# A change to a kernel

A Trainium2 kernel in Tile. Each change is traced through the code before it is run; then its result is given, and at the end why.

## The inputs

From the reference program:

~~~python
D_MODEL = 2048
BATCH = 1
SEQ = 512
DEPTH = 1
D_MIX = D_MODEL
N_MIXERS = 4
MIX_W = D_MIX // N_MIXERS
IN_COLS = 6 * MIX_W
S5_GROUP_CH = 16
S5_GROUPS = MIX_W // S5_GROUP_CH
S5_STATE = 64
CONV_WIDTH = 31
LRU_HEADS = 8
LRU_HEAD_DIM = MIX_W // LRU_HEADS
LRU_CONV_WIDTH = 4
LRU_C = 8.0
POOL_WINDOWS = (2, 4, 8, 16)
POOL_GROUP_W = MIX_W // len(POOL_WINDOWS)
FFN_DIM = 5504
FFN_CONV_WIDTH = 3
EPS = 1e-6
kernel_name = "hybrid_parallel_s5_conformer_rglru_pool"
_first_inputs = setup_inputs
_narrow_inputs = setup_inputs
~~~

The reference program's inputs, by name, type and shape:

~~~text
x: float32 [1, 512, 2048]
norm_mix_g: float32 [1, 2048]
w_in: float32 [1, 2048, 3072]
s5_lam_re: float32 [1, 32, 64]
s5_lam_im: float32 [1, 32, 64]
s5_log_step: float32 [1, 32]
s5_b_re: float32 [1, 32, 64, 16]
s5_b_im: float32 [1, 32, 64, 16]
s5_c_re: float32 [1, 32, 16, 64]
s5_c_im: float32 [1, 32, 16, 64]
s5_d: float32 [1, 512]
s5_w_glu: float32 [1, 512, 512]
s5_b_glu: float32 [1, 512]
cv_w_dw: float32 [1, 31, 512]
cv_b_dw: float32 [1, 512]
cv_ln_g: float32 [1, 512]
cv_ln_b: float32 [1, 512]
cv_w_pw: float32 [1, 512, 512]
cv_b_pw: float32 [1, 512]
lru_w_conv: float32 [1, 4, 512]
lru_b_conv: float32 [1, 512]
lru_w_r: float32 [1, 8, 64, 64]
lru_b_r: float32 [1, 512]
lru_w_i: float32 [1, 8, 64, 64]
lru_b_i: float32 [1, 512]
lru_lam: float32 [1, 512]
pool_w: float32 [1, 4, 128, 128]
pool_scale: float32 [1, 512]
w_out: float32 [1, 2048, 2048]
norm_ffn_g: float32 [1, 2048]
ffn_w_up: float32 [1, 2048, 11008]
ffn_w_dw: float32 [1, 3, 5504]
ffn_b_dw: float32 [1, 5504]
ffn_w_down: float32 [1, 5504, 2048]
norm_final_g: float32 [2048]
~~~

## The kernel

This version passes the check below. Parts that the changes do not touch are left out, as marked.

~~~python
import numpy as np
import concourse.bacc as _bacc
import concourse.bass as bass
import concourse.tile as tile
from concourse import mybir
from concourse.bass_utils import run_bass_kernel_spmd as _run
F32 = mybir.dt.float32
F32R = mybir.dt.float32r
I32 = mybir.dt.int32
AF = mybir.ActivationFunctionType
ALU = mybir.AluOpType
ADD, SUB, MUL = ALU.add, ALU.subtract, ALU.mult
P = 128
D = 2048
S = 512
KT = D // P
MW = 512
FFN = 5504
NF = FFN // P
EPS = 1e-6
CW = 31
PACK = [
# ... lines 23 to 27 left out
OFF = {}
# ... lines 29 to 32 left out
NPACK = _o
NS = 272
MAGIC = 12582912.0
HALF1 = 22
class Kernel:
    def __init__(self, tc, a, out):
        self.tc, self.nc, self.a, self.out = tc, tc.nc, a, out
        self.gens = []
    def prm(self, name, i=0, n=1):
        o, _ = OFF[name]
        return self.par[:, o + i:o + i + n]
    def tt(self, out, x, y, op, eng=None):
        (eng or self.nc.vector).tensor_tensor(out, x, y, op=op)
    def stt(self, out, x, s, y, op0, op1):
        self.nc.vector.scalar_tensor_tensor(out, x, s, y, op0=op0, op1=op1)
    def ts(self, out, x, s0, s1, op0, op1=None, eng=None):
        eng = eng or self.nc.vector
        if op1 is None:
            eng.tensor_scalar(out, x, s0, None, op0=op0)
        else:
            eng.tensor_scalar(out, x, s0, s1, op0=op0, op1=op1)
    def act(self, out, x, f, scale=1.0, bias=0.0):
        self.nc.scalar.activation(out, x, f, scale=scale, bias=bias)
    def tmp(self, tag, w=512, dt=F32, pool=None):
        self.nt += 1
        return (pool or self.tp).tile([P, w], dt, tag=tag, name=f"{tag}_{self.nt}")
    def at(self, i, dt=F32R):
        self.nt += 1
        return self.ap.tile([P, S], dt, tag=f"A{i}", name=f"A{i}_{self.nt}")
    def mt(self, i, dt=F32):
        self.nt += 1
        return self.mp.tile([P, S], dt, tag=f"M{i}", name=f"M{i}_{self.nt}")
    def pa(self, w=512):
        self.nt += 1
        return self.psA.tile([P, w], F32, tag="a", name=f"pa{self.nt}")
    def pb(self, w=512):
        self.nt += 1
        return self.psB.tile([P, w], F32, tag="b", name=f"pb{self.nt}")
    def mm(self, ps, l, r, start, stop):
        self.nc.tensor.matmul(ps, lhsT=l, rhs=r, start=start, stop=stop)
    def mm3(self, ps, lh, ll, rh, rl, start, stop):
        self.mm(ps, lh, rh, start, False)
        self.mm(ps, lh, rl, False, False)
        self.mm(ps, ll, rh, False, stop)
    def split_to(self, hi, lo, src, scale=None):
        if scale is None:
            self.nc.scalar.copy(hi, src)
            self.tt(lo, src, hi.bitcast(F32), SUB)
        else:
            self.act(hi, src, AF.Copy, scale=scale)
            self.stt(lo, src, scale, hi.bitcast(F32), MUL, SUB)
    def split(self, src, tag):
        hi, lo = self.tmp(tag + "h", dt=F32R), self.tmp(tag + "l", dt=F32R)
        self.split_to(hi, lo, src)
        return hi, lo
    def plan(self, srcs):
        self.srcs, self.staged, self.used = srcs, {}, 0
    def stage_upto(self, n):
        n = min(n, len(self.srcs))
        while len(self.staged) < n:
            i = len(self.staged)
            with self.tc.high_priority(self.hp):
                raw = self.wp.tile([P, 1024], F32, tag="raw", name=f"raw{i}")
                src = self.srcs[i]
                dst = raw if src.ndim == 2 else raw.rearrange("p (k c)->p k c", k=src.shape[1])
                hi = self.wp.tile([P, 1024], F32R, tag="hi", name=f"hi{i}")
                lo = self.wp.tile([P, 1024], F32R, tag="lo", name=f"lo{i}")
                if i == 0:
                    for k in range(2):
                        c = slice(512 * k, 512 * k + 512)
                        self.nc.sync.dma_start(raw[:, c], src[:, k])
                        self.split_to(hi[:, c], lo[:, c], raw[:, c])
                else:
                    self.nc.sync.dma_start(dst, src)
                    self.split_to(hi, lo, raw)
            self.staged[i] = (hi, lo)
    def chunk(self):
        self.stage_upto(self.used + 2)
        c = self.staged[self.used]
        self.used += 1
        return c
    def add(self, gen, weight):
        self.gens.append((gen, weight))
    def pump(self, budget):
        idle = 0
        while budget > 0 and self.gens and idle < len(self.gens):
            g, w = self.gens.pop(0)
            self.gens.append((g, w))
            try:
                for n in range(w):
                    cost = next(g)
                    if cost is None:
                        idle += 1
                        break
                    idle = 0
                    budget -= cost
            except StopIteration:
                self.gens.pop()
                idle = 0
    def finish(self, gen):
        self.gens = [(g, w) for g, w in self.gens if g is not gen]
        for _ in gen:
            pass
    def rstd_bc(self, acc, n, dst):
        nc = self.nc
        ps = self.pb()
        for t in range(4):
            self.mm(ps[:, t:t + 1], acc[:, t * P:(t + 1) * P], self.ones[:, 0:1], True, True)
        r = self.tmp("tiny", 16, pool=self.cp)
        v, s, y, w = r[:, 0:4], r[:, 4:8], r[:, 8:12], r[:, 12:16]
        self.ts(v, ps[:, 0:4], 1.0 / n, EPS, MUL, ADD)
        self.act(s, v, AF.Sqrt)
        nc.vector.reciprocal(y, s)
        self.tt(w, y, y, MUL)
        self.tt(w, w, v, MUL)
        self.ts(w, w, -0.5, 1.5, MUL, ADD)
        self.tt(y, y, w, MUL)
        ps2 = self.pb()
        for t in range(4):
            self.mm(ps2[:, t * P:(t + 1) * P], y[:, t:t + 1].broadcast_to([P, P]), self.prm("eye", 0, 128), True, True)
        nc.scalar.copy(dst, ps2)
    def exp_acc(self, out, x, k, r, t, d, ki):
        self.ts(k, x, 1.4426950408889634, MAGIC, MUL, ADD)
        yield 400
        self.ts(k, k, MAGIC, None, SUB)
        self.stt(r, k, -0.693359375, x, MUL, ADD)
        yield 800
        self.stt(r, k, 2.12194440e-4, r, MUL, ADD)
        self.act(t, r, AF.Tanh, scale=0.5)
        self.ts(d, t, -1.0, 1.0, MUL, ADD)
        yield 800
        self.nc.vector.reciprocal(d, d)
        yield 1900
        self.stt(out, t, 1.0, d, ADD, MUL)
        self.ts(k, k, 127.0, 0.0, ADD, ALU.max)
        yield 800
        self.ts(k, k, 255.0, 8388608.0, ALU.min, MUL)
        self.nc.vector.tensor_copy(ki, k)
        yield 800
        self.tt(out, out, ki.bitcast(F32), MUL)
        yield 400
    def s5_prep(self):
        nc, a = self.nc, self.a
        V = nc.vector
        with self.tc.tile_pool(name="prep", bufs=1) as pp:
            cnt = [0]
            def T(w=NS, dt=F32):
                cnt[0] += 1
                return pp.tile([P, w], dt, name=f"pr{cnt[0]}")
            self.BB = [self.mt(12 + e).rearrange("p (r c)->p r c", r=2) for e in range(2)]
            self.CC = [self.mt(14 + e).rearrange("p (r c)->p r c", r=2) for e in range(2)]
            lam = pp.tile([P, 3, NS], F32, name="lamp")
            nc.sync.dma_start(lam, a["s5_lam"])
            bch = pp.tile([P, 2, 256], F32, name="bch")
            nc.sync.dma_start(bch, a["s5_bch"])
            bst = pp.tile([P, 2, 256], F32, name="bst")
            nc.sync.dma_start(bst, a["s5_bst"])
            cst = pp.tile([P, 2, 256], F32, name="cst")
# ... lines 191 to 199 left out
            self.ts(k, th, 0.15915494309189535, MAGIC, MUL, ADD)
            self.ts(k, k, MAGIC, None, SUB)
            yield 800
            self.stt(th, k, -6.28125, th, MUL, ADD)
# ... lines 204 to 210 left out
            self.act(sh, th, AF.Sin, scale=0.5)
            em, ea, q2 = T(), T(), T()
            self.act(t, ar, AF.Tanh, scale=0.5)
            self.ts(d, t, -1.0, 1.0, MUL, ADD)
            yield 400
            V.reciprocal(d, d)
            yield 1900
            self.stt(em, t, 2.0, d, MUL, MUL)
            self.ts(ea, em, 1.0, None, ADD)
            yield 800
            self.stt(q2, sh, 2.0, sh, MUL, MUL)
# ... lines 222 to 260 left out
            def cmul(o_r, o_i, xr, xi, yr, yi, wa):
                self.tt(o_r, xr, yr, MUL, nc.gpsimd)
                self.tt(wa, xi, yi, MUL, nc.gpsimd)
                self.tt(o_r, o_r, wa, SUB, nc.gpsimd)
                self.tt(o_i, xr, yi, MUL, nc.gpsimd)
                self.tt(wa, xi, yr, MUL, nc.gpsimd)
                self.tt(o_i, o_i, wa, ADD, nc.gpsimd)
            wa = T(256)
            BB = self.BB
# ... lines 270 to 279 left out
            CC = self.CC
# ... lines 281 to 286 left out
            b32 = pp.tile([P, 2, 16, 32], F32, name="b32")
            c32 = pp.tile([P, 2, 2, 16, 32], F32, name="c32")
            nc.gpsimd.memset(b32, 0.0)
            nc.gpsimd.memset(c32, 0.0)
            for gp in range(2):
                h, c = slice(64 * gp, 64 * gp + 64), slice(16 * gp, 16 * gp + 16)
                nc.scalar.copy(b32[h, 0, :, c], br2[h])
                nc.scalar.copy(b32[h, 1, :, c], bi2[h])
                nc.scalar.copy(c32[h, 0, 0, :, c], v3(cst[:, 0])[h])
                nc.scalar.mul(c32[h, 0, 1, :, c], v3(cst[:, 1])[h], -1.0)
                nc.scalar.copy(c32[h, 1, 0, :, c], v3(CC[0][:, 0])[h])
                nc.scalar.copy(c32[h, 1, 1, :, c], cl[h])
            ps = self.pb()
            for m in range(2):
                for j in range(16):
                    q, jj = divmod(j, 4)
                    o = ps[32 * jj:32 * jj + 32, 128 * m + 32 * q:128 * m + 32 * q + 32]
                    self.mm(o, b32[:, 0, j], c32[:, m, 0, j], True, False)
                    self.mm(o, b32[:, 1, j], c32[:, m, 1, j], False, True)
            yield 10
            for jj in range(4):
                rows = slice(32 * jj, 32 * jj + 32)
                for m, t, o in ((0, 0, 0), (1, 0, 64), (0, 1, 64)):
                    c0 = o + 32 * (jj % 2)
                    src = ps[rows, 128 * m:128 * m + 128].rearrange("p (q c)->p q c", q=4)
                    dh, dl = (x[rows, :, t, c0:c0 + 32] for x in (self.Dh, self.Dl))
                    nc.scalar.copy(dh, src)
                    self.tt(dl, src, dh.bitcast(F32), SUB)
                yield 600
    def s5_main(self):
        nc = self.nc
        sp = self.s5p
        for q in range(4):
            u = self.mixed[q]
            uh = sp.tile([P, 2, 256], F32R, tag="uh", name=f"uh{q}")
            ul = sp.tile([P, 2, 256], F32R, tag="ul", name=f"ul{q}")
            u3 = u.rearrange("p (t i)->p t i", t=2)
            nc.scalar.copy(uh, u3)
            self.tt(ul, u3, uh.bitcast(F32), SUB)
            yield 600
            bh = sp.tile([P, 2, 2, 2, 64], F32R, tag="bh", name=f"bh{q}")
            bl = sp.tile([P, 2, 2, 2, 64], F32R, tag="bl", name=f"bl{q}")
            for e in range(2):
                for gp in range(2):
                    m = self.prm("mask", gp)
                    self.ts(bh[:, e, :, gp], self.BB[e][:, :, 64 * q:64 * q + 64], m, None, MUL)
                    self.stt(bl[:, e, :, gp], self.BB[e][:, :, 64 * q:64 * q + 64], m, bh[:, e, :, gp].bitcast(F32), MUL, SUB)
                yield 800
            X = sp.tile([P, 4, 2, 257], F32, tag="X", name=f"X{q}")
            nc.gpsimd.memset(X[:, :, :, 0:1], 0.0)
            for jj in range(4):
                rows = slice(32 * jj, 32 * jj + 32)
                ps = self.pb().rearrange("p (r i)->p r i", r=2)
                for ri in range(2):
                    for e in range(2):
                        l_h, l_l = bh[rows, e, ri], bl[rows, e, ri]
                        self.mm3(ps[:, ri], l_h, l_l, uh[rows, e], ul[rows, e], e == 0, e == 1)
                nc.scalar.copy(X[:, jj, :, 1:257], ps)
                yield 10
            for lev, dd, up in [(l, 1 << l, True) for l in range(8)] + [(l, 1 << l, False) for l in range(6, -1, -1)]:
                if up:
                    tgt, srcs = slice(2 * dd, 257, 2 * dd), slice(dd, 257 - dd, 2 * dd)
                    n = 128 // dd
                else:
                    tgt, srcs = slice(3 * dd, 257, 2 * dd), slice(2 * dd, 257 - dd, 2 * dd)
                    n = 128 // dd - 1
                if n >= 100:
                    for jj in range(4):
                        j = 4 * q + jj
                        Tg, Y = X[:, jj, :, tgt], X[:, jj, :, srcs]
                        w = lambda c: self.PW[:, lev, c, j:j + 1]
                        self.stt(Tg, Y, w(0), Tg, MUL, ADD)
                        self.stt(Tg[:, 0], Y[:, 1], w(1), Tg[:, 0], MUL, ADD)
# ... lines 360 to 374 left out
            for e in range(2):
                for gp in range(2):
                    hs = slice(64 * gp, 64 * gp + 64)
                    for par in range(2):
                        c0 = 64 * e + 32 * par + 16 * gp
                        s = self.CC[e][hs].rearrange("p r (q w t h)->p r q w t h", q=4, w=2, t=2)[:, :, q, :, par, :]
                        dh = cp[hs, 0].rearrange("p r (w t) c->p r w t c", t=2)[:, :, :, par, c0:c0 + 16]
                        dl = cp[hs, 1].rearrange("p r (w t) c->p r w t c", t=2)[:, :, :, par, c0:c0 + 16]
                        nc.gpsimd.tensor_copy(dh, s)
                        self.tt(dl, s, dh.bitcast(F32), SUB, nc.gpsimd)
            yield 10
            yq = self.tmp("bk1")
            for pair in range(2):
                ps = self.pb(256)
                r64 = slice(64 * pair, 64 * pair + 64)
                for t in range(2):
                    self.mm3(ps, self.Dh[r64, q, t], self.Dl[r64, q, t], uh[r64, t], ul[r64, t], t == 0, False)
                for par in range(2):
                    jj = 2 * pair + par
                    xh = sp.tile([P, 2, 256], F32R, tag="xh", name=f"xh{q}_{jj}")
                    xl = sp.tile([P, 2, 256], F32R, tag="xl", name=f"xl{q}_{jj}")
                    nc.scalar.copy(xh, X[:, jj, :, 0:256])
                    self.tt(xl, X[:, jj, :, 0:256], xh.bitcast(F32), SUB)
                    yield 610
                    for ri in range(2):
                        self.mm3(ps, cp[:, 0, ri, jj], cp[:, 1, ri, jj], xh[:, ri], xl[:, ri], False, par == 1 and ri == 1)
                yp = sp.tile([P, 256], F32, tag="yp", name=f"yp{q}_{pair}")
                nc.scalar.copy(yp, ps)
                for e in range(2):
                    nc.gpsimd.dma_start(yq[r64, 256 * e:256 * e + 256], yp[64 * e:64 * e + 64])
                yield 10
            y = self.tmp("bk2")
            self.stt(y.rearrange("p (i t)->p t i", t=2), u3, self.prm("s5_d", q), yq.rearrange("p (t i)->p t i", t=2), MUL, ADD)
            yield 663
            self.act(u, y, AF.Gelu_apprx_tanh)
            yield 10
        self.s5_done = True
    def square(self, ins):
        ps = [self.pb() for _ in range(4)]
        for k in range(4):
            if k % 2 == 0:
                wh, wl = self.chunk()
            xh, xl = ins(k)
            for o in range(4):
                c = slice((k % 2) * 512 + o * P, (k % 2) * 512 + o * P + P)
                self.mm3(ps[o], wh[:, c], wl[:, c], xh, xl, k == 0, k == 3)
        return ps
    def cv_in(self, c, pv, pg):
        hv, gg = self.tmp("cva"), self.tmp("cva")
        self.stt(hv, pv, 0.5, self.rstd, MUL, MUL)
        self.tt(gg, pg, self.rstd, MUL)
        self.act(gg, gg, AF.Tanh, scale=0.5)
        h = self.tmp("h")
        self.stt(h, gg, 1.0, hv, ADD, MUL)
        return (h,)
    def dwconv(self, acc, x, taps, name, c, bias):
        w = lambda d: self.prm(name, c * taps + taps - 1 - d)
        self.act(acc, x, AF.Identity, scale=w(0), bias=self.prm(bias, c))
        yield 10
        for d in range(1, taps):
            self.stt(acc[:, d:], x[:, 0:S - d], w(d), acc[:, d:], MUL, ADD)
            yield 663
    def cv_conv(self, c, h):
        acc = self.mt(4 + c)
        self.mixed[4 + c] = acc
        yield from self.dwconv(acc, h, CW, "cv_w", c, "cv_b")
    def cv_norm(self):
        nc = self.nc
        accs = self.mixed[4:8]
        s1 = self.tmp("cvb")
        self.tt(s1, accs[0], accs[1], ADD)
        for c in (2, 3):
            self.tt(s1, s1, accs[c], ADD)
            yield 600
        mu = self.pb()
        self.mm(mu, self.inv, s1, True, True)
        for c in range(4):
            self.tt(accs[c], accs[c], mu, SUB)
            yield 600
        s2 = self.tmp("cvb")
        nc.scalar.square(s2, accs[0])
        for c in range(1, 4):
            sq = self.tmp("cvc")
            nc.scalar.square(sq, accs[c])
            self.tt(s2, s2, sq, ADD)
            yield 600
        rs = self.tmp("cvb")
        self.rstd_bc(s2, MW, rs)
        yield 1000
        for c in range(4):
            t = self.tmp("cvc")
            self.tt(accs[c], accs[c], rs, MUL)
            g, b = self.half[:, 4 + c:5 + c], self.half[:, 8 + c:9 + c]
            self.act(t, accs[c], AF.Tanh, scale=g, bias=b)
# ... lines 469 to 471 left out
    def lru_in(self, c, px, pg):
        x, g = self.tmp("h"), self.mt(8 + c)
        self.tt(x, px, self.rstd, MUL)
        self.tt(g, pg, self.rstd, MUL)
        self.act(g, g, AF.Gelu_apprx_tanh)
        self.mixed[8 + c] = g
        return (x,)
    def lru(self, c, x):
        nc = self.nc
        raw = self.tmp("swr", 256)
# ... lines 482 to 486 left out
        xc = self.tmp("l_x")
        yield from self.dwconv(xc, x, 4, "lru_w", c, "lru_b")
        xh, xl = self.split(xc, "lx")
        yield 600
        pr, pi = self.pb(), self.pb()
        self.mm3(pr, wh[:, 0:P], wl[:, 0:P], xh, xl, True, True)
        self.mm3(pi, wh[:, P:], wl[:, P:], xh, xl, True, True)
        r, i, a, z = (self.tmp(t) for t in ("l_r", "l_i", "l_a", "l_z"))
        self.act(r, pr, AF.Tanh, scale=0.5, bias=self.half[:, 12 + c:13 + c])
        self.act(i, pi, AF.Tanh, scale=0.5, bias=self.half[:, 16 + c:17 + c])
        yield 10
# ... lines 498 to 501 left out
        for _ in range(2):
# ... lines 503 to 517 left out
    def pool_in(self, c, px):
        x = self.tmp("h")
        self.tt(x, px, self.rstd, MUL)
        return (x,)
# ... lines 522 to 538 left out
    def pool_out(self, c, hi, lo):
        raw = self.tmp("swr", 256)
        self.nc.gpsimd.dma_start(raw[:, 0:P], self.a["pool_w"][c])
        wh, wl = self.tmp("swh", 256, F32R), self.tmp("swl", 256, F32R)
        self.split_to(wh[:, 0:P], wl[:, 0:P], raw[:, 0:P])
        xh, xl = self.split(self.mixed[12 + c], "lx")
        ps = self.pb()
        self.mm3(ps, wh[:, 0:P], wl[:, 0:P], xh, xl, True, True)
        self.split_to(hi, lo, ps, self.prm("pool_s", c))
    def consts(self):
# ... lines 549 to 559 left out
        x, e, k, r, t, d, s, s2, p, m = v[:10]
# ... lines 561 to 571 left out
        for c in (13, 11, 9, 7, 5, 3, 1):
            self.tt(p, p, s2, MUL)
            self.ts(p, p, 1.0 / c, None, ADD)
            yield 300
        self.tt(p, p, s, MUL)
        self.stt(m, p, 2.0, m, MUL, ADD)
        self.ts(self.lc[:, 0:4], m, -4.0, None, MUL)
        self.ts(self.lc[:, 4:8], m, 2.0, None, MUL)
        yield 500
    def main(self):
        tc, nc, a = self.tc, self.nc, self.a
        self.nt = 0
        self.hp = 2000
        self.bud = 4000
        self.s5_done = False
        with (
            tc.manual_schedule(engines={mybir.EngineType.SP}),
            tc.tile_pool(name="cp", bufs=1) as cp,
            tc.tile_pool(name="ap", bufs=1) as ap,
            tc.tile_pool(name="mp", bufs=1) as mp,
            tc.tile_pool(name="wp", bufs=2) as wp,
            tc.tile_pool(name="psA", bufs=4, space=bass.MemoryType.PSUM) as psA,
            tc.tile_pool(name="psB", bufs=4, space=bass.MemoryType.PSUM) as psB,
        ):
# ... lines 596 to 617 left out
            self.par = cp.tile([P, NPACK], F32, name="par")
            self.ones = cp.tile([P, 1], F32, name="ones")
            nc.vector.memset(self.ones, 1.0)
            self.inv = cp.tile([P, P], F32, name="inv")
            nc.vector.memset(self.inv, 1.0 / MW)
            self.half = cp.tile([P, 20], F32, name="half")
            self.lc = cp.tile([P, 8], F32, name="lc")
            self.rstd = cp.tile([P, S], F32, name="rstd")
            self.mixed = [None] * 16
            with tc.tile_pool(name="s5k", bufs=1) as s5k:
                self.PW = s5k.tile([P, 8, 3, 16], F32, name="PW")
                self.Dh = s5k.tile([P, 4, 2, P], F32R, name="Dh")
                self.Dl = s5k.tile([P, 4, 2, P], F32R, name="Dl")
                nc.gpsimd.memset(self.Dh.bitcast(F32), 0.0)
                nc.gpsimd.memset(self.Dl.bitcast(F32), 0.0)
                self.mixers(s5k)
            self.tail()
    def xload(self, kt):
        nc = self.nc
        with self.tc.high_priority(self.hp):
            x = self.mt(kt)
            nc.sync.dma_start(x, self.a["xT"][:, kt])
            self.hh[kt], self.hl[kt] = self.at(kt), self.at(16 + kt)
            self.split_to(self.hh[kt], self.hl[kt], x, self.gmix[:, kt:kt + 1])
            if kt == 0:
                nc.scalar.square(self.acc, x)
            else:
                q = self.tmp("sq")
                nc.scalar.square(q, x)
                self.tt(self.acc, self.acc, q, ADD, nc.gpsimd)
    def proj_tile(self, budget):
        ps = self.pa()
        for h in range(2):
            wh, wl = self.chunk()
            for k in range(8):
                kt = 8 * h + k
                c = slice(k * P, k * P + P)
                self.mm3(ps, wh[:, c], wl[:, c], self.hh[kt], self.hl[kt], kt == 0, kt == 15)
            if h == 0:
                self.pump(budget)
        return ps
    def mixers(self, s5k):
        tc, nc = self.tc, self.nc
        self.hh, self.hl = [None] * 16, [None] * 16
        with tc.tile_pool(name="tp0", bufs=2) as tp0:
            self.tp = tp0
            self.gmix = tp0.tile([P, 16], F32, name="gmix")
            nc.sync.dma_start(self.gmix, self.a["g_mix"])
            self.acc = self.tmp("acc")
            ps = [self.pa() for _ in range(4)]
            self.stage_upto(1)
            for kt in (0, 1):
                self.xload(kt)
            prep = None
            for i in range(8):
                if i < 7:
# ... lines 674 to 676 left out
                if i == 2:
                    nc.sync.dma_start(self.par, self.a["par"])
                    prep = self.s5_prep()
                    self.add(prep, 1)
                wh, wl = self.chunk()
                for k, o in [(k, o) for k in range(2) for o in range(4)] if i < 7 else [(k, o) for o in range(4) for k in range(2)]:
                    kt = 2 * i + k
                    c = slice(k * S + o * P, k * S + o * P + P)
                    self.mm3(ps[o], wh[:, c], wl[:, c], self.hh[kt], self.hl[kt], kt == 0, kt == 15)
                if i == 5:
                    with tc.high_priority(self.hp):
                        self.rstd_bc(self.acc, D, self.rstd)
                self.pump(3500)
            for q in range(4):
                u = self.mt(q)
                self.mixed[q] = u
                v = lambda x: x.rearrange("p (i t)->p t i", t=2)
                self.tt(u.rearrange("p (t i)->p t i", t=2), v(ps[q]), v(self.rstd), MUL)
            first = self.proj_tile(self.bud)
            self.finish(prep)
        with (
            tc.tile_pool(name="tp", bufs=1) as tp,
            tc.tile_pool(name="tp2", bufs=2) as tp2,
            tc.tile_pool(name="tp4", bufs=4) as tp4,
            tc.tile_pool(name="s5p", bufs=1) as s5p,
        ):
            self.tp, self.s5p = tp, s5p
            many = {"cva": tp2, "cvb": tp2, "cvc": tp2, "h": tp4}
            base_tmp = self.tmp
            self.tmp = lambda tag, w=512, dt=F32, pool=None: base_tmp(tag, w, dt, pool or many.get(tag))
            self.Cpad = s5p.tile([P, 2, 2, 4, P], F32R, name="Cpad")
            nc.gpsimd.memset(self.Cpad.bitcast(F32), 0.0)
            s5, cv, lp = self.s5_main(), self.chain(0), self.chain(1)
            self.add(lp, 3)
            self.add(cv, 3)
            self.add(s5, 2)
            cst = self.consts()
            self.add(cst, 1)
            self.inbox, self.done = [[], []], [0, 0]
            for n in range(12):
                c = n % 4
                if n == 3:
                    self.finish(cst)
                fin, run = ((self.cv_in, self.cv_conv), (self.lru_in, self.lru), (self.pool_in, self.pool))[n // 4]
                ps = [first] if n == 0 else []
                ps += [self.proj_tile(self.bud) for _ in range((2 if n < 8 else 1) - len(ps))]
                self.until(n - 3)
                self.inbox[n >= 4].append((run, (c,) + fin(c, *ps)))
            self.until(12)
            self.out_proj(s5, cv)
            self.tmp = base_tmp
    def until(self, n):
        while self.done[0] < min(n, 4) or self.done[1] < n - 4:
            self.pump(500)
    def chain(self, i):
        while self.done[i] < (4, 8)[i]:
            if self.done[i] >= len(self.inbox[i]):
                yield None
                continue
            f, args = self.inbox[i][self.done[i]]
            yield from f(*args)
            self.done[i] += 1
        if i == 0:
            yield from self.cv_norm()
    def out_proj(self, s5, cv):
        tc, nc, a = self.tc, self.nc, self.a
        mh, ml = [None] * 16, [None] * 16
        for c in range(4):
            mh[8 + c], ml[8 + c] = self.at(c), self.at(4 + c)
            self.split_to(mh[8 + c], ml[8 + c], self.mixed[8 + c])
        self.x2 = [self.at(16 + d, F32) for d in range(16)]
        for d in range(16):
            nc.gpsimd.dma_start(self.x2[d], a["xT"][:, d])
        for c in range(4):
            mh[12 + c], ml[12 + c] = self.at(8 + c), self.at(12 + c)
            self.pool_out(c, mh[12 + c], ml[12 + c])
        def quad(q, order, budget):
            ps = [self.pa() for _ in range(4)]
            for n, k0 in enumerate(order):
                wh, wl = self.chunk()
                for k, o in [(k, o) for k in range(2) for o in range(4)] if n < 3 else [(k, o) for o in range(4) for k in range(2)]:
                    c = slice(k * S + o * P, k * S + o * P + P)
                    self.mm3(ps[o], wh[:, c], wl[:, c], mh[k0 + k], ml[k0 + k], n == 0 and k == 0, n == 3 and k == 1)
                self.pump(budget)
            return ps
        for q in range(4):
            ps = quad(q, (8, 10, 12, 14), self.bud)
            for o in range(4):
                self.tt(self.x2[4 * q + o], self.x2[4 * q + o], ps[o], ADD)
        self.finish(cv)
        def sin(base):
            def f(k):
                h, l = self.tmp("l_r" if k % 2 else "l_a", dt=F32R), self.tmp("l_i" if k % 2 else "l_z", dt=F32R)
                self.split_to(h, l, self.mixed[base + k])
                return h, l
            return f
        ps = self.square(sin(4))
        for c in range(4):
            self.act(self.mixed[4 + c], ps[c], AF.Identity, bias=self.prm("b_pw", c))
        self.finish(s5)
        ps = self.square(sin(0))
        for o in range(4):
            t = self.tmp("cva")
            self.act(t, ps[o], AF.Tanh, scale=0.5, bias=self.half[:, o:o + 1])
            self.stt(self.mixed[o], t, 1.0, self.mixed[o], ADD, MUL)
        for n, k in enumerate((4, 5, 6, 7, 0, 1, 2, 3)):
            mh[k], ml[k] = self.at(2 * n), self.at(2 * n + 1)
            self.split_to(mh[k], ml[k], self.mixed[k], 0.5 if k < 4 else None)
        self.quad = quad
    def tail(self):
        tc, nc, a = self.tc, self.nc, self.a
        self.gens = []
        with tc.tile_pool(name="bp", bufs=1) as bp, tc.tile_pool(name="fp", bufs=2) as fp:
            self.tp = fp
            h2, l2 = [], []
            acc = fp.tile([P, S], F32, tag="acc", name="acc2")
            for q in range(4):
                ps = self.quad(q, (4, 6, 0, 2), 0)
                for o in range(4):
                    d = 4 * q + o
                    x = self.x2[d]
                    self.tt(x, x, ps[o], ADD)
                    h2.append(bp.tile([P, S], F32R, name=f"h2_{d}"))
                    l2.append(bp.tile([P, S], F32R, name=f"l2_{d}"))
                    self.split_to(h2[d], l2[d], x, self.prm("g_ffn", d))
                    self.sumsq(acc, x, d == 0)
            rstd = self.cp.tile([P, S], F32, name="rstd2")
            self.rstd_bc(acc, D, rstd)
            acc = fp.tile([P, S], F32, tag="acc", name="acc3")
            for f0, f1 in ((0, HALF1), (HALF1, NF)):
                acts = []
                for f in range(f0, f1):
                    pp = []
                    for t in range(2):
                        ps = self.pa() if t == 0 else self.pb()
                        pp.append(ps)
                        for h in range(2):
                            wh, wl = self.chunk()
# ... lines 815 to 829 left out
                for sw in range(2):
                    ps = [self.pa() if d < 4 else self.pb() for d in range(8)]
                    for n, f in enumerate(range(f0, f1)):
# ... lines 833 to 835 left out
                        for d in range(8):
                            c = slice(d * P, d * P + P)
                            self.mm3(ps[d], wh[:, c], wl[:, c], ah, al, n == 0, f == f1 - 1)
                    for d in range(8):
                        x = self.x2[8 * sw + d]
                        self.tt(x, x, ps[d], ADD)
                        if f1 == NF:
                            self.sumsq(acc, x, sw == 0 and d == 0)
            self.rstd_bc(acc, D, rstd)
            for d in range(16):
                x = self.x2[d]
                self.stt(x, x, self.prm("g_fin", d), rstd, MUL, MUL)
                nc.sync.dma_start(self.out[:, d], x)
    def sumsq(self, acc, x, first):
        if first:
            self.nc.scalar.square(acc, x)
        else:
            q = self.tmp("sq")
            self.nc.scalar.square(q, x)
            self.tt(acc, acc, q, ADD)
def kernel(x, norm_mix_g, w_in, s5_lam_re, s5_lam_im, s5_log_step, s5_b_re, s5_b_im,
           s5_c_re, s5_c_im, s5_d, s5_w_glu, s5_b_glu, cv_w_dw, cv_b_dw, cv_ln_g, cv_ln_b,
# ... lines 858 to 861 left out
    C = np.ascontiguousarray
# ... lines 863 to 875 left out
    par = C(np.concatenate([vals[n].astype(np.float32) for n, _ in PACK], 1))
# ... lines 877 to 885 left out
    def diag(w):
        o = np.zeros((P, 4, P), np.float32)
        for h in range(8):
            r = slice(64 * (h % 2), 64 * (h % 2) + 64)
            o[r, h // 2, r] = f(w)[h]
        return o
    tiles = lambda w: C(f(w).reshape(KT, P, -1, P).transpose(2, 1, 0, 3))
    ins = {
        "par": par, "g_mix": C(col(norm_mix_g[0])), "xT": C(kt(f(x)[0].T)), "w_a": C(kt(f(w_in)[0, :, :MW])), "w_b": tiles(f(w_in)[0, :, MW:]),
# ... lines 895 to 900 left out
    aps = {n: nc.dram_tensor(n, v.shape, F32, kind="ExternalInput").ap() for n, v in ins.items()}
    out = nc.dram_tensor("out", (P, KT, S), F32, kind="ExternalOutput").ap()
# ... lines 903 to 908 left out
~~~

## The check

Each version is built for the chip and then run in the instruction-level simulator with its race detector on. The run must end, and the outputs must be finite and agree with the reference within bounds. A version can fail by a data race, a semaphore race, a deadlock, NaN or inf, wrong values, a read of memory that it has not written, or a refusal by the build. The simulator fills memory that was never written with NaN and refuses most reads of bytes that still belong to an earlier tile. Tile gives a tile its slot at its first write; tiles of one tag take their slots in the order in which the code first writes them, while other ready work may be reordered; a deadlock over slots is found when the kernel is built.

## Change 1, to the kernel above

~~~diff
--- before.py
+++ after.py
@@ -37,7 +37,6 @@
 class Kernel:
     def __init__(self, tc, a, out):
         self.tc, self.nc, self.a, self.out = tc, tc.nc, a, out
-        self.gens = []
     def prm(self, name, i=0, n=1):
         o, _ = OFF[name]
         return self.par[:, o + i:o + i + n]
@@ -110,47 +109,92 @@
         self.stage_upto(self.used + 2)
         c = self.staged[self.used]
         self.used += 1
+        self.front()
         return c
     def add(self, gen, weight):
         self.gens.append((gen, weight))
+    def step(self, gw):
+        try:
+            v = next(gw[0])
+        except StopIteration:
+            return "end"
+        if v == "PE":
+            self.parked.append(gw)
+        elif v == "S":
+            self.waiting.append(gw)
+        return v
+    def front(self):
+        parked, self.parked = self.parked, []
+        self.gens += self.waiting
+        self.waiting = []
+        for gw in parked:
+            v = self.step(gw)
+            if v not in ("PE", "S", "end"):
+                self.fresh.append(gw)
+    def after(self, budget):
+        pending, self.pending = self.pending, []
+        for f in pending:
+            f()
+            budget -= 600
+        fresh, self.fresh = self.fresh, []
+        for gw in fresh:
+            v = self.step(gw)
+            if v not in ("PE", "S", "end"):
+                self.gens.append(gw)
+        self.pump(budget)
     def pump(self, budget):
         idle = 0
         while budget > 0 and self.gens and idle < len(self.gens):
-            g, w = self.gens.pop(0)
-            self.gens.append((g, w))
-            try:
-                for n in range(w):
-                    cost = next(g)
-                    if cost is None:
-                        idle += 1
-                        break
-                    idle = 0
-                    budget -= cost
-            except StopIteration:
-                self.gens.pop()
+            gw = self.gens.pop(0)
+            keep = True
+            for _ in range(gw[1]):
+                v = self.step(gw)
+                if v in ("PE", "S", "end"):
+                    keep = False
+                    break
+                if v is None:
+                    idle += 1
+                    break
                 idle = 0
+                budget -= v
+            if keep:
+                self.gens.append(gw)
+    def alive(self, gen):
+        return any(g is gen for g, _ in self.gens + self.parked + self.waiting + self.fresh)
     def finish(self, gen):
-        self.gens = [(g, w) for g, w in self.gens if g is not gen]
-        for _ in gen:
-            pass
+        while self.alive(gen):
+            self.front()
+            self.after(2000)
     def rstd_bc(self, acc, n, dst):
         nc = self.nc
+        yield "PE"
         ps = self.pb()
         for t in range(4):
             self.mm(ps[:, t:t + 1], acc[:, t * P:(t + 1) * P], self.ones[:, 0:1], True, True)
         r = self.tmp("tiny", 16, pool=self.cp)
         v, s, y, w = r[:, 0:4], r[:, 4:8], r[:, 8:12], r[:, 12:16]
+        yield 10
         self.ts(v, ps[:, 0:4], 1.0 / n, EPS, MUL, ADD)
         self.act(s, v, AF.Sqrt)
+        yield 200
         nc.vector.reciprocal(y, s)
+        yield 200
         self.tt(w, y, y, MUL)
+        yield 200
         self.tt(w, w, v, MUL)
+        yield 200
         self.ts(w, w, -0.5, 1.5, MUL, ADD)
+        yield 200
         self.tt(y, y, w, MUL)
+        yield "PE"
         ps2 = self.pb()
         for t in range(4):
             self.mm(ps2[:, t * P:(t + 1) * P], y[:, t:t + 1].broadcast_to([P, P]), self.prm("eye", 0, 128), True, True)
         nc.scalar.copy(dst, ps2)
+        yield 10
+    def run(self, gen):
+        for _ in gen:
+            pass
     def exp_acc(self, out, x, k, r, t, d, ki):
         self.ts(k, x, 1.4426950408889634, MAGIC, MUL, ADD)
         yield 400
@@ -159,8 +203,9 @@
         yield 800
         self.stt(r, k, 2.12194440e-4, r, MUL, ADD)
         self.act(t, r, AF.Tanh, scale=0.5)
+        yield "S"
         self.ts(d, t, -1.0, 1.0, MUL, ADD)
-        yield 800
+        yield 400
         self.nc.vector.reciprocal(d, d)
         yield 1900
         self.stt(out, t, 1.0, d, ADD, MUL)
@@ -211,6 +256,7 @@
             self.act(sh, th, AF.Sin, scale=0.5)
             em, ea, q2 = T(), T(), T()
             self.act(t, ar, AF.Tanh, scale=0.5)
+            yield "S"
             self.ts(d, t, -1.0, 1.0, MUL, ADD)
             yield 400
             V.reciprocal(d, d)
@@ -296,6 +342,8 @@
                 nc.scalar.mul(c32[h, 0, 1, :, c], v3(cst[:, 1])[h], -1.0)
                 nc.scalar.copy(c32[h, 1, 0, :, c], v3(CC[0][:, 0])[h])
                 nc.scalar.copy(c32[h, 1, 1, :, c], cl[h])
+            yield "S"
+            yield "PE"
             ps = self.pb()
             for m in range(2):
                 for j in range(16):
@@ -312,7 +360,7 @@
                     dh, dl = (x[rows, :, t, c0:c0 + 32] for x in (self.Dh, self.Dl))
                     nc.scalar.copy(dh, src)
                     self.tt(dl, src, dh.bitcast(F32), SUB)
-                yield 600
+            yield 2400
     def s5_main(self):
         nc = self.nc
         sp = self.s5p
@@ -334,14 +382,20 @@
                 yield 800
             X = sp.tile([P, 4, 2, 257], F32, tag="X", name=f"X{q}")
             nc.gpsimd.memset(X[:, :, :, 0:1], 0.0)
-            for jj in range(4):
-                rows = slice(32 * jj, 32 * jj + 32)
-                ps = self.pb().rearrange("p (r i)->p r i", r=2)
-                for ri in range(2):
-                    for e in range(2):
-                        l_h, l_l = bh[rows, e, ri], bl[rows, e, ri]
-                        self.mm3(ps[:, ri], l_h, l_l, uh[rows, e], ul[rows, e], e == 0, e == 1)
-                nc.scalar.copy(X[:, jj, :, 1:257], ps)
+            for pair in range(2):
+                yield "PE"
+                pss = []
+                for jj in (2 * pair, 2 * pair + 1):
+                    rows = slice(32 * jj, 32 * jj + 32)
+                    ps = self.pb().rearrange("p (r i)->p r i", r=2)
+                    for ri in range(2):
+                        for e in range(2):
+                            l_h, l_l = bh[rows, e, ri], bl[rows, e, ri]
+                            self.mm3(ps[:, ri], l_h, l_l, uh[rows, e], ul[rows, e], e == 0, e == 1)
+                    pss.append(ps)
+                yield 10
+                for w in range(2):
+                    nc.scalar.copy(X[:, 2 * pair + w, :, 1:257], pss[w])
                 yield 10
             for lev, dd, up in [(l, 1 << l, True) for l in range(8)] + [(l, 1 << l, False) for l in range(6, -1, -1)]:
                 if up:
@@ -385,24 +439,33 @@
             yield 10
             yq = self.tmp("bk1")
             for pair in range(2):
+                xs = []
+                for par in range(2):
+                    jj = 2 * pair + par
+                    xh = self.tmp("xh", dt=F32R).rearrange("p (r i)->p r i", r=2)
+                    xl = self.tmp("xl", dt=F32R).rearrange("p (r i)->p r i", r=2)
+                    nc.scalar.copy(xh, X[:, jj, :, 0:256])
+                    yield 10
+                    self.tt(xl, X[:, jj, :, 0:256], xh.bitcast(F32), SUB)
+                    xs.append((xh, xl))
+                    yield 610
+                yield "PE"
                 ps = self.pb(256)
                 r64 = slice(64 * pair, 64 * pair + 64)
                 for t in range(2):
                     self.mm3(ps, self.Dh[r64, q, t], self.Dl[r64, q, t], uh[r64, t], ul[r64, t], t == 0, False)
                 for par in range(2):
-                    jj = 2 * pair + par
-                    xh = sp.tile([P, 2, 256], F32R, tag="xh", name=f"xh{q}_{jj}")
-                    xl = sp.tile([P, 2, 256], F32R, tag="xl", name=f"xl{q}_{jj}")
-                    nc.scalar.copy(xh, X[:, jj, :, 0:256])
-                    self.tt(xl, X[:, jj, :, 0:256], xh.bitcast(F32), SUB)
-                    yield 610
+                    xh, xl = xs[par]
                     for ri in range(2):
+                        jj = 2 * pair + par
                         self.mm3(ps, cp[:, 0, ri, jj], cp[:, 1, ri, jj], xh[:, ri], xl[:, ri], False, par == 1 and ri == 1)
+                yield 10
                 yp = sp.tile([P, 256], F32, tag="yp", name=f"yp{q}_{pair}")
                 nc.scalar.copy(yp, ps)
                 for e in range(2):
                     nc.gpsimd.dma_start(yq[r64, 256 * e:256 * e + 256], yp[64 * e:64 * e + 64])
                 yield 10
+            yield "S"
             y = self.tmp("bk2")
             self.stt(y.rearrange("p (i t)->p t i", t=2), u3, self.prm("s5_d", q), yq.rearrange("p (t i)->p t i", t=2), MUL, ADD)
             yield 663
@@ -446,11 +509,13 @@
         for c in (2, 3):
             self.tt(s1, s1, accs[c], ADD)
             yield 600
+        yield "PE"
         mu = self.pb()
         self.mm(mu, self.inv, s1, True, True)
+        yield 10
         for c in range(4):
             self.tt(accs[c], accs[c], mu, SUB)
-            yield 600
+        yield 2400
         s2 = self.tmp("cvb")
         nc.scalar.square(s2, accs[0])
         for c in range(1, 4):
@@ -459,8 +524,7 @@
             self.tt(s2, s2, sq, ADD)
             yield 600
         rs = self.tmp("cvb")
-        self.rstd_bc(s2, MW, rs)
-        yield 1000
+        yield from self.rstd_bc(s2, MW, rs)
         for c in range(4):
             t = self.tmp("cvc")
             self.tt(accs[c], accs[c], rs, MUL)
@@ -488,9 +552,11 @@
         yield from self.dwconv(xc, x, 4, "lru_w", c, "lru_b")
         xh, xl = self.split(xc, "lx")
         yield 600
+        yield "PE"
         pr, pi = self.pb(), self.pb()
         self.mm3(pr, wh[:, 0:P], wl[:, 0:P], xh, xl, True, True)
         self.mm3(pi, wh[:, P:], wl[:, P:], xh, xl, True, True)
+        yield 10
         r, i, a, z = (self.tmp(t) for t in ("l_r", "l_i", "l_a", "l_z"))
         self.act(r, pr, AF.Tanh, scale=0.5, bias=self.half[:, 12 + c:13 + c])
         self.act(i, pi, AF.Tanh, scale=0.5, bias=self.half[:, 16 + c:17 + c])
@@ -583,9 +649,9 @@
         self.nt = 0
         self.hp = 2000
         self.bud = 4000
+        self.gens, self.parked, self.waiting, self.fresh, self.pending = [], [], [], [], []
         self.s5_done = False
         with (
-            tc.manual_schedule(engines={mybir.EngineType.SP}),
             tc.tile_pool(name="cp", bufs=1) as cp,
             tc.tile_pool(name="ap", bufs=1) as ap,
             tc.tile_pool(name="mp", bufs=1) as mp,
@@ -630,7 +696,8 @@
                 self.Dl = s5k.tile([P, 4, 2, P], F32R, name="Dl")
                 nc.gpsimd.memset(self.Dh.bitcast(F32), 0.0)
                 nc.gpsimd.memset(self.Dl.bitcast(F32), 0.0)
-                self.mixers(s5k)
+                with tc.manual_schedule(engines=None):
+                    self.mixers(s5k)
             self.tail()
     def xload(self, kt):
         nc = self.nc
@@ -653,8 +720,7 @@
                 kt = 8 * h + k
                 c = slice(k * P, k * P + P)
                 self.mm3(ps, wh[:, c], wl[:, c], self.hh[kt], self.hl[kt], kt == 0, kt == 15)
-            if h == 0:
-                self.pump(budget)
+            self.after(budget)
         return ps
     def mixers(self, s5k):
         tc, nc = self.tc, self.nc
@@ -678,20 +744,21 @@
                     nc.sync.dma_start(self.par, self.a["par"])
                     prep = self.s5_prep()
                     self.add(prep, 1)
+                if i == 4:
+                    self.add(self.rstd_bc(self.acc, D, self.rstd), 1)
                 wh, wl = self.chunk()
                 for k, o in [(k, o) for k in range(2) for o in range(4)] if i < 7 else [(k, o) for o in range(4) for k in range(2)]:
                     kt = 2 * i + k
                     c = slice(k * S + o * P, k * S + o * P + P)
                     self.mm3(ps[o], wh[:, c], wl[:, c], self.hh[kt], self.hl[kt], kt == 0, kt == 15)
-                if i == 5:
-                    with tc.high_priority(self.hp):
-                        self.rstd_bc(self.acc, D, self.rstd)
-                self.pump(3500)
-            for q in range(4):
+                self.after(3500)
+            def u_in(q):
                 u = self.mt(q)
                 self.mixed[q] = u
                 v = lambda x: x.rearrange("p (i t)->p t i", t=2)
                 self.tt(u.rearrange("p (t i)->p t i", t=2), v(ps[q]), v(self.rstd), MUL)
+            for q in range(4):
+                self.pending.append(lambda q=q: u_in(q))
             first = self.proj_tile(self.bud)
             self.finish(prep)
         with (
@@ -721,13 +788,15 @@
                 ps = [first] if n == 0 else []
                 ps += [self.proj_tile(self.bud) for _ in range((2 if n < 8 else 1) - len(ps))]
                 self.until(n - 3)
-                self.inbox[n >= 4].append((run, (c,) + fin(c, *ps)))
+                self.pending.append(lambda i=int(n >= 4), c=c, fin=fin, run=run, ps=ps: self.inbox[i].append((run, (c,) + fin(c, *ps))))
+            self.after(2000)
             self.until(12)
             self.out_proj(s5, cv)
             self.tmp = base_tmp
     def until(self, n):
         while self.done[0] < min(n, 4) or self.done[1] < n - 4:
-            self.pump(500)
+            self.front()
+            self.after(500)
     def chain(self, i):
         while self.done[i] < (4, 8)[i]:
             if self.done[i] >= len(self.inbox[i]):
@@ -757,12 +826,15 @@
                 for k, o in [(k, o) for k in range(2) for o in range(4)] if n < 3 else [(k, o) for o in range(4) for k in range(2)]:
                     c = slice(k * S + o * P, k * S + o * P + P)
                     self.mm3(ps[o], wh[:, c], wl[:, c], mh[k0 + k], ml[k0 + k], n == 0 and k == 0, n == 3 and k == 1)
-                self.pump(budget)
+                self.after(budget)
             return ps
+        def resid(q, ps):
+            for o in range(4):
+                self.tt(self.x2[4 * q + o], self.x2[4 * q + o], ps[o], ADD)
         for q in range(4):
             ps = quad(q, (8, 10, 12, 14), self.bud)
-            for o in range(4):
-                self.tt(self.x2[4 * q + o], self.x2[4 * q + o], ps[o], ADD)
+            self.pending.append(lambda q=q, ps=ps: resid(q, ps))
+        self.after(0)
         self.finish(cv)
         def sin(base):
             def f(k):
@@ -785,7 +857,6 @@
         self.quad = quad
     def tail(self):
         tc, nc, a = self.tc, self.nc, self.a
-        self.gens = []
         with tc.tile_pool(name="bp", bufs=1) as bp, tc.tile_pool(name="fp", bufs=2) as fp:
             self.tp = fp
             h2, l2 = [], []
@@ -801,7 +872,7 @@
                     self.split_to(h2[d], l2[d], x, self.prm("g_ffn", d))
                     self.sumsq(acc, x, d == 0)
             rstd = self.cp.tile([P, S], F32, name="rstd2")
-            self.rstd_bc(acc, D, rstd)
+            self.run(self.rstd_bc(acc, D, rstd))
             acc = fp.tile([P, S], F32, tag="acc", name="acc3")
             for f0, f1 in ((0, HALF1), (HALF1, NF)):
                 acts = []
@@ -841,7 +912,7 @@
                         self.tt(x, x, ps[d], ADD)
                         if f1 == NF:
                             self.sumsq(acc, x, sw == 0 and d == 0)
-            self.rstd_bc(acc, D, rstd)
+            self.run(self.rstd_bc(acc, D, rstd))
             for d in range(16):
                 x = self.x2[d]
                 self.stt(x, x, self.prm("g_fin", d), rstd, MUL, MUL)
~~~

### Trace

1. The diff in order.
- `__init__`, `main`: the five scheduler lists move to `main`.
- `chunk`: calls `front()` after staging.
- `step/front/after/pump/alive/finish`: "PE" parks a generator until the next `front`, and "S" puts it aside until the next `front`.
- `rstd_bc`: becomes a generator; `pb` tiles and "tiny" are held over yields.
- `exp_acc`, `s5_prep`: new yields.
- `s5_main`: two `pb` tiles per pair; `xh`/`xl` move from `sp` to `self.tmp`, two of each per pair.
- `cv_norm`, `lru`: PE yields.
- `manual_schedule` now wraps `mixers` with `engines=None`, and no longer covers `tail`.
- `proj_tile`, `mixers`, `main` loop, `out_proj`: `pending` closures read `pa` tiles later.
- `tail`: runs `rstd_bc` to its end.

2. Is `self.rstd` written before `u_in` reads it? It is added at i=4 and `pump(3500)` reaches it, giving "PE". At i=5 `front` traces the first matmuls, after that trip's loads as before; the old call also sat at i=5. `after` then traces `ts` and Sqrt. Five more steps reach the second "PE", beside at most about five steps of `prep`. Three pumps of 3500 give 10500, against about 800 plus 5·1900 = 10300 at the dearest printed cost before the closing `yield 2400`. At the latest, `front` in the first `proj_tile` chunk traces `nc.scalar.copy(dst, ps2)` before `after` runs `u_in`. The printed costs put the write first; lines of `s5_prep` are left out.

3. Does the fifth `pa` tile block? Four slots hold `ps[0..3]`; `first` writes a fifth before `u_in(0)` is traced. `u_in` is on VectorE and needs `rstd` and `ps[q]`, neither of which follows the blocked matmul on PE. PE waits and VectorE frees the slot, so there is no cycle. `resid` has the same form: the four old tiles are read by adds that need only finished matmuls.

4. Are `h` tiles safe at four buffers? The `h` of n=4 needs that of n=0 released; `self.until(n - 3)` at n=4 asks `done[0] >= 1`. At n=8 it asks `done[0] >= 4` and `done[1] >= 1`. Every reader is traced before the new first write.

5. `pb` has four buffers. S5 can hold two, `lru` two, `cv_norm` one, so five in one `front`. The fifth waits on an evacuation such as `self.act(r, pr, ...)` or the X copy, and these need only earlier matmuls. They come first in `fresh`, which closes that doubt taken alone.

6. Now `xh`. `xh = self.tmp("xh", dt=F32R)` goes through the replaced `tmp`: `pool or many.get(tag)`. `many` holds only cva, cvb, cvc and h, so the pool is `self.tp`, that is `tc.tile_pool(name="tp", bufs=1)`. There is one slot for "xh" and one for "xl". The old loop traced the matmuls of one `jj` before the next `xh`. The new loop writes xh(par 0), xl(par 0), then `nc.scalar.copy(xh, ...)` for par 1, while the matmuls that read `xs[0]` come only after `yield "PE"`.

7. What does the second copy wait for? The slot is free only when par 0's matmuls have finished. Those are traced later, on PE. By itself this resolves if PE can reach them without anything that sits behind the copy on ScalarE. Is ScalarE in program order? `manual_schedule(engines={SP})` becomes `engines=None`; the design of explicit PE and S points only makes sense with every engine kept in code order. The Trainium skill's PSUM page gives the ScalarE and VectorE queues as strict FIFO, so once issued so, the blocked copy holds all later ScalarE work; `xl` of par 1 holds VectorE likewise.

8. Which PE work between the copy and par 0's matmuls needs ScalarE or VectorE work behind it? Weights first. `chunk(k)` stages chunk k+1. If the copy is in pump k and "PE" in pump k+1, PE meets the matmuls of chunk k+1, staged before the copy, and `front` of chunk k+2 issues the S5 matmuls before those of chunk k+2. That span survives.

9. Does it take longer? The S5 weight is 2, and its turns are (xh0, xl0), (xh1, xl1), (PE) or the shifted pairing (xl0, xh1), (xl1, PE). Between two S5 turns `lp` takes three steps and `cv` three: 6·663 = 3978 for convolutions, just below 4000. With `lru` in `lp`, three steps can cost 900 + 900 + 600 = 2400, plus 3·663 = 1989, which is 4389. The budget is then spent before the S5 turn, and "PE" falls in pump k+2. Its matmuls come at `front` of chunk k+3, behind chunk k+2's matmuls on PE. Chunk k+2 was staged in `chunk(k+1)`, whose `nc.scalar.copy(hi, src)` lies after the blocked xh1 copy. The cycle: xh1 copy waits for xh0 release; that waits for S5 matmuls; these wait behind chunk k+2 matmuls; those wait for `hi`, behind the xh1 copy.

10. A second route: `lru` traces `self.split(xc, "lx")` after the xh1 copy, yields 600, then parks before S5. `front` issues its matmuls first, and their `lxh` comes from ScalarE behind the blocked copy. That closes the same cycle. Eight pairs (4 q × 2) pass this window beside eight `lru` items, so at least one hit is likely. Exact phases depend on left-out lines of `lru`, `s5_main` and `consts`.

11. Remaining places. `xh` as [P,512] rearranged to (2, 256) matches the X slice in shape. `xl` on VectorE reads SBUF legally. The tags move 2 KiB each from one single-buffer pool to another, so space is level. "tiny" has one live user at a time. `finish` loops while a list holds the generator, and `front` brings back parked and waiting ones. PSUM accumulation in `ps` still starts at `t == 0` and stops at the last `ri`. In `tail`, `run` consumes the generator in full.

12. Weighing: values and first writes hold on the printed lines. The fault is two live tiles in a one-buffer tag, with the release behind in-order work on PE that depends on the blocked ScalarE queue. It depends on interleaving, but eight windows and two routes make it probable. The forecast is a deadlock over slots, found at build.

Verdict before the run: it deadlocks (chance of passing: 20 in 100).

### Result

The version deadlocked.

~~~text
DeadlockException: Deadlock detected!
Tile xh_236_2591 (needed by I-2593, InstTensorCopy from kernel.py::447) is waiting for a slot of tag 'xh' of pool 'tp' (bufs=1); all of that tag's slots are held by xh_232_2552.
Tile raw43_2765 (needed by I-2768, InstDMACopy from kernel.py::105) is waiting for a slot of tag 'raw' of pool 'wp' (bufs=2); all of that tag's slots are held by raw41_2601, raw42_2696.
If the tiles on a line above must be live at the same time, raise bufs= for their tag or give some of them another tag.
  line 974, in kernel: with tile.TileContext(nc) as tc:
~~~

## Trying a fix

Steps 6 to 9 found this. In the message `xh_236` (I-2593, the copy of par 1) waits for the single slot of 'xh' in `tp`, held by `xh_232` of par 0, whose matmuls follow the next `yield "PE"`. `raw43`, behind `raw41` and `raw42`, is the staging that stops with it.

~~~diff
--- before.py
+++ after.py
@@ -443,6 +443,6 @@
                 for par in range(2):
                     jj = 2 * pair + par
-                    xh = self.tmp("xh", dt=F32R).rearrange("p (r i)->p r i", r=2)
-                    xl = self.tmp("xl", dt=F32R).rearrange("p (r i)->p r i", r=2)
+                    xh = self.tmp(("xh", "bh")[par], dt=F32R, pool=(self.tp, sp)[par]).rearrange("p (r i)->p r i", r=2)
+                    xl = self.tmp(("xl", "bl")[par], dt=F32R, pool=(self.tp, sp)[par]).rearrange("p (r i)->p r i", r=2)
                     nc.scalar.copy(xh, X[:, jj, :, 0:256])
                     yield 10
~~~

Par 1 now takes the 2 KiB slots of `bh` and `bl`, whose last printed readers, the matmuls into `X`, are traced before it. Every reuse, in pair 1 or the next `q`, follows matmuls already traced, and no space is added. The left-out lines after the scan likely do not read `bh`. The risks are faults behind this one: five `pb` tiles in one `front`, the timing of `self.rstd`, and `tail` outside `manual_schedule`. Passing is somewhat more likely than not. Chance of passing: 64 in 100.

The patched version passed the check.

The run confirms that slots apart from par 0's, those of `bh` and `bl`, remove the deadlock over slots found when the kernel is built; the patched version was not run on a chip. That no left-out line reads `bh` or `bl` after par 1's copies is not shown in print; the check found no such fault. The fault is cured, not hidden. The next `q`'s `bh` and `bl` now need the slots that pair 1's matmuls release, and those matmuls are traced before them. A `yield "PE"` with par 0's matmuls before par 1's copy is another place to mend, not run here.

## Why change 1 failed

A first write needs a released slot, a rule that the message itself gives, so two tiles of a one-buffer tag cannot both be live when the release of the first lies in work that the second holds up. That `engines=None` keeps code order is inferred.

The earlier kernel also had one xh slot, but traced each `jj`'s matmuls before the next `xh`.

On a chip. The build stops while the instructions are being ordered, so no program exists and nothing reaches a chip.

The trace in hindsight. Steps 6 to 9 decided it, and step 9's chunk numbers fit the message: with k = 39, chunk 41 is staged after the copy, and raw43, staged in `chunk` 42, needs the slot of raw41, whose `split_to` stands behind the copy. Step 9 leaves out that `until` also calls `front`, with no chunk between, so the S5 matmuls may be traced at such a call instead; behind chunk 41's matmuls they close the same cycle. The message does not say which route of steps 9 and 10 occurred.

Step 10 is false in "eight `lru` items": `chain(1)` runs eight items, four `lru` and four `pool`. Step 1 is false in "the five scheduler lists move": only `gens` moves, the other four are new. Its "`main` loop" is also misnamed: the loop over `n` that defers `fin` stands in `mixers`, not in `main`.

Step 7 rested on a guess about `engines=None`; steps 2, 9 and 10 on left-out lines. The patched version keeps the deferred `u_in`, `resid` and `pb` uses, which settles the doubts of steps 2, 3 and 5 for the check.

To carry over. When a change moves a tile's readers behind a yield, count how many tiles of that tag are first written before the last reader of the oldest is traced, and compare with the bufs of the pool the tag really resolves to, including defaults such as `many.get(tag)`. A count above bufs does not deadlock by itself; it does if a reader that must release the slot stands behind work that the waiting write holds up.
